# A change to a kernel

A Trainium2 kernel in Tile. Each change is traced through the code before it is run; then its result is given, and at the end why.

## The inputs

From the reference program:

~~~python
D_MODEL = 2048
BATCH = 1
SEQ = 256
DEPTH = 1
D_MIX = D_MODEL
D_MLSTM = D_MIX // 2
D_HGRN = D_MIX - D_MLSTM
M_HEADS = 4
M_DV = D_MLSTM // M_HEADS
M_DQK = M_DV // 2
H_HEADS = 8
H_DH = D_HGRN // H_HEADS
CONV_W = 4
CHUNK = 64
D_FF = int(math.ceil(8 * D_MODEL / 3 / 256)) * 256
N_MOD = 6
EPS = 1e-5
DEEPNORM_ALPHA = (2 * DEPTH) ** 0.25
DEEPNORM_BETA = (8 * DEPTH) ** -0.25
IN_COLS = (2 * M_HEADS * M_DQK,
           D_MLSTM,
           D_MLSTM,
           M_HEADS,
           M_HEADS,
           D_HGRN,
           D_HGRN,
           D_HGRN,
           D_HGRN)
D_IN = sum(IN_COLS)
SPLIT_IDX = tuple(int(s) for s in np.cumsum(IN_COLS)[:-1])
kernel_name = "hymba_mlstm_hgrn2_deepnorm_adaln"
_first_inputs = setup_inputs
_narrow_inputs = setup_inputs
~~~

The reference program's inputs, by name, type and shape:

~~~text
x: float32 [1, 256, 2048]
c: float32 [1, 2048]
w_mod: float32 [1, 2048, 12288]
b_mod: float32 [1, 12288]
w_in: float32 [1, 2048, 7176]
conv_w: float32 [1, 4, 1024]
conv_b: float32 [1, 1024]
b_igate: float32 [1, 4]
b_fgate: float32 [1, 4]
mlstm_norm_w: float32 [1, 1024]
hgrn_norm_w: float32 [1, 1024]
lb_logits: float32 [1, 1024]
w_out: float32 [1, 2048, 2048]
ln1_g: float32 [1, 2048]
ln1_b: float32 [1, 2048]
w_gate: float32 [1, 2048, 5632]
w_up: float32 [1, 2048, 5632]
w_down: float32 [1, 5632, 2048]
ln2_g: float32 [1, 2048]
ln2_b: float32 [1, 2048]
~~~

## The kernel

This version passes the check below. Parts that the changes do not touch are left out, as marked.

~~~python
import concourse.bass as bass
from concourse import mybir
F32 = mybir.dt.float32
F32R = mybir.dt.float32r
U8 = mybir.dt.uint8
AF = mybir.ActivationFunctionType
ALU = mybir.AluOpType
P = 128
T = 256
D = 2048
KT = D // P
DFF = 5632
FB = DFF // P
ALPHA = 2.0 ** 0.25
EPS = 1e-5
LEVELS = (2, 4, 8, 16, 32)
SECT = {"fq": 3080, "qk": 0, "i": 5128, "g": 6152, "v": 1024, "o": 2048}
GROUP_TILES = [("fq", 0), ("fq", 1), ("fq", 2), ("fq", 3), ("qk", 0), ("qk", 1), ("g", 0), ("g", 1), ("i", 0), ("i", 1), ("v", 0), ("v", 1)]
LATE = ("o",)
NG = 4
KG = KT // NG
PK = {}
_at = 0
for _n, _w in (("bmod", 96), ("cw", 32), ("cb", 8), ("mn", 8), ("hn", 8), ("lb", 8), ("l1g", 16), ("l1b", 16), ("l2g", 16), ("l2b", 16), ("big", 1), ("bfg", 1), ("c", 16)):
    PK[_n] = (_at, _at + _w)
    _at += _w
NPK = _at
NCST = 576
NMK = 384
PE_SECT = ()
DVE_SECT = ()
RATE = (0.3, 1.5, 1)
CFG = dict(big=12, med=9, wr=5, mr=3, wh=3, wl=3, s5=3, t=4)
def win_plan():
    plan = []
    for k in range(KG):
        for c in range(2):
            plan.append((k, 1, SECT["fq"] + 1024 * c, 1024))
    def four(k0, s, c0):
        if s in "iv":
            plan.extend([(k0, 2, c0, 512), (k0 + 2, 2, c0, 512)])
        else:
            plan.extend([(k0, 4, c0, 256), (k0, 4, c0 + 256, 256)])
    for g in range(NG):
        for s, i in GROUP_TILES[4 if g == 0 else 0 :]:
            four(g * KG, s, SECT[s] + 512 * i)
    for s in LATE:
        for i in range(2):
            for g in range(NG):
                four(g * KG, s, SECT[s] + 512 * i)
    return plan
def build(nc, tc, d):
    from contextlib import ExitStack
    with ExitStack() as ctx:
        cst = ctx.enter_context(tc.tile_pool(name="cst", bufs=1))
        wr = ctx.enter_context(tc.tile_pool(name="wr", bufs=CFG["wr"]))
        wh = ctx.enter_context(tc.tile_pool(name="wh", bufs=CFG["wh"]))
        wl = ctx.enter_context(tc.tile_pool(name="wl", bufs=CFG["wl"]))
        mr = ctx.enter_context(tc.tile_pool(name="mr", bufs=CFG["mr"]))
        big = ctx.enter_context(tc.tile_pool(name="big", bufs=CFG["big"]))
        med = ctx.enter_context(tc.tile_pool(name="med", bufs=CFG["med"]))
        sm = ctx.enter_context(tc.tile_pool(name="sm", bufs=2))
        psp = ctx.enter_context(tc.tile_pool(name="psp", bufs=8, space=bass.MemoryType.PSUM))
        cnt = [0]
        def A(dt=F32, n=2048, name="a"):
            cnt[0] += 1
            return big.tile([P, n], dt, tag="a", name=f"{name}{cnt[0]}")
        def M(n=1024, name="m"):
            cnt[0] += 1
            return med.tile([P, n], F32, tag="m", name=f"{name}{cnt[0]}")
        def ps():
            cnt[0] += 1
            return psp.tile([P, 512], F32, tag="ps", name=f"ps{cnt[0]}")
        def S(n, tag, p=P, bufs=None, dt=F32):
            cnt[0] += 1
            kw = {} if bufs is None else {"bufs": bufs}
            return sm.tile([p, n], dt, tag=tag, name=f"{tag}{cnt[0]}", **kw)
        sets = {AF.Exp: "natural_log_exp_and_others", AF.Ln: "natural_log_exp_and_others", AF.Silu: "silu_and_others", AF.Sigmoid: "sigmoid_and_others"}
        table = {"set": None, "load": None, "used": []}
        order = mybir.DependencyInfo(mybir.DependencyClass.NoSync, mybir.DependencyReason.DATA)
        def use_set(f):
            if table["set"] == sets[f]:
                return
            load = nc.scalar.preload_act_table_set(sets[f]).ins
            for i in table["used"]:
                tc.add_manual_dep(load, i.name, order, reason="table")
            table.update(set=sets[f], load=load, used=[])
        def act(out, in_, f, **kw):
            if f in sets:
                use_set(f)
            i = nc.scalar.activation(out, in_, f, **kw).ins
            if f in sets:
                tc.add_manual_dep(i, table["load"].name, order, reason="table")
                table["used"].append(i)
        tt = nc.vector.tensor_tensor
        ts = nc.vector.tensor_scalar
        stt = nc.vector.scalar_tensor_tensor
        mm = nc.tensor.matmul
        cb = A(name="cb")
        crow = M(name="crow")
        nc.sync.dma_start(crow[0:1], d["c"][:, 0:1024])
        nc.sync.dma_start(crow[64:65], d["c"][:, 1024:2048])
        pk = cst.tile([P, NPK], F32, name="pk")
        nc.sync.dma_start(pk, d["pk"])
        kc = cst.tile([P, NCST], F32, name="kc")
        mk = cst.tile([P, NMK], U8, name="mk")
        def pc(n, i=0, w=1):
            return pk[:, PK[n][0] + i : PK[n][0] + i + w]
        ident = kc[:, 0:128]
        eps = cst.tile([P, 1], F32, name="eps")
        nc.gpsimd.memset(eps, EPS)
        ones = {}
        for n in (128, 256, 768, 2048):
            ones[n] = cst.tile([P, P], F32, name=f"ones{n}")
            nc.gpsimd.memset(ones[n], 1.0 / n)
        one = cst.tile([P, P], F32, name="one1")
        nc.gpsimd.memset(one, 1.0)
        for i in range(4):
            o = ps()
            p0 = 64 * (i // 2)
            mm(o, one[p0 : p0 + 1, :], crow[p0 : p0 + 1, 512 * (i % 2) : 512 * (i % 2) + 512], start=True, stop=True)
            act(cb[:, 512 * i : 512 * i + 512], o, AF.Silu)
        init = cst.tile([P, 96], F32, name="init")
        nc.vector.tensor_copy(init, pc("bmod", 0, 96))
        for s in (1, 2, 4, 5):
            ts(init[:, 16 * s : 16 * s + 16], pc("bmod", 16 * s, 16), 1.0, None, ALU.add)
        ca = cst.tile([P, 16], F32, name="ca")
        act(ca, pc("c", 0, 16), AF.Silu)
        modc = cst.tile([P, 96], F32, name="modc")
        def mod(j):
            a = S(1, "ma", bufs=4)
            for w in range(2):
                t = mr.tile([P, 1024], F32, tag="m", name=f"m{j}_{w}")
                nc.sync.dma_start(t, d["wmod"][2 * j + w])
                i0, o = (init[:, j : j + 1], a) if w == 0 else (a, modc[:, j : j + 1])
                nc.vector.tensor_tensor_reduce(t, t, cb[:, 1024 * w : 1024 * w + 1024], 1.0, i0, ALU.mult, ALU.add, o)
                yield
        def run(gen):
            for _ in gen:
                pass
        def mod_pe(i, s):
            acc = psp.tile([P, 512], F32, tag="ps", name=f"mp{s}")
            for k in range(KT):
                for w in range(2):
                    t = mr.tile([P, 1024], F32, tag="m", name=f"mk{s}_{k}_{w}")
                    nc.sync.dma_start(t, d["wmk"][2 * (KT * i + k) + w])
                    for j in range(4):
                        q = slice(32 * j, 32 * j + 32)
                        mm(acc[q, T * w : T * w + T], ca[:, k : k + 1].broadcast_to([P, 32]), t[:, T * j : T * j + T], start=k == 0 and w == 0, stop=k == KT - 1, tile_position=(0, 32 * j), skip_group_check=True)
                    if k < KT - 1 or w == 0:
                        yield
            row = S(512, "s5", bufs=CFG["s5"])
            act(row, acc, AF.Copy)
            o = ps()
            for j in range(4):
                nc.tensor.transpose(o[:, P * j : P * j + P], row[:, P * j : P * j + P], ident)
            for w in range(2):
                for e in range(2):
                    c = slice(16 * s + 8 * w + e, 16 * s + 8 * w + 8, 2)
                    a = P * (2 * w + e)
                    tt(modc[:, c], o[:, a : a + P : 32], init[:, c], ALU.add)
            yield
        def col(s, k):
            return modc[:, 16 * s + k : 16 * s + k + 1]
        def wtile(src, n=2048, cut=1024):
            for a in range(0, n, cut):
                m = min(cut, n - a)
                cnt[0] += 1
                r = wr.tile([P, 1024], F32, tag="w", name=f"wr{cnt[0]}")
                nc.sync.dma_start(r[:, :m], src[a // cut][:, :m])
                h = wh.tile([P, 1024], F32R, tag="h", name=f"wh{cnt[0]}")
                act(h[:, :m], r[:, :m], AF.Copy)
                l = wl.tile([P, 1024], F32R, tag="l", name=f"wl{cnt[0]}")
                tt(l[:, :m], r[:, :m], h[:, :m].bitcast(F32), ALU.subtract)
                yield h, l
        def split(hi, lo, src):
            act(hi, src, AF.Copy)
            tt(lo, src, hi.bitcast(F32), ALU.subtract)
        def pair(n):
            return [A(F32R, name=f"{n}h{i}") for i in range(2)], [A(F32R, name=f"{n}l{i}") for i in range(2)]
        def kt(tiles, k):
            t = tiles[k // 8]
            return t[:, (k % 8) * T : (k % 8) * T + T]
        def gB(banks, h, l, nk, n, uh, ul, k0, first, last):
            for b in range(n // P):
                o = banks[b // 2][:, (b % 2) * T : (b % 2) * T + T]
                for k in range(nk):
                    wsl = slice(k * n + b * P, k * n + b * P + P)
                    st = first and k == 0 and b % 2 == 0
                    en = last and k == nk - 1
                    mm(o, h[:, wsl], kt(uh, k0 + k), start=st, stop=False, skip_group_check=True)
                    mm(o, h[:, wsl], kt(ul, k0 + k), start=False, stop=False, skip_group_check=True)
                    mm(o, l[:, wsl], kt(uh, k0 + k), start=False, stop=en, skip_group_check=True)
        def gA(banks, h, l, nk, n, uh, ul, k0, first, last):
            for t in range(2):
                o = banks[t][:, :n]
                for k in range(nk):
                    w = slice(k * n, k * n + n)
                    a = kt(uh, k0 + k)[:, t * P : t * P + P]
                    b = kt(ul, k0 + k)[:, t * P : t * P + P]
                    mm(o, a, h[:, w], start=first and k == 0, stop=False, skip_group_check=True)
                    mm(o, a, l[:, w], start=False, stop=False, skip_group_check=True)
                    mm(o, b, h[:, w], start=False, stop=last and k == nk - 1, skip_group_check=True)
        uh, ul = pair("u")
        xt = {}
        def make_u(k):
            u = S(T, "t", bufs=CFG["t"])
            if k % 4 == 0:
                xt["t"] = M(name="xT")
                nc.sync.dma_start(xt["t"], d["x"][k // 4])
            act(u, xt["t"][:, (k % 4) * T : (k % 4) * T + T], AF.Identity, scale=col(1, k), bias=col(0, k))
            split(kt(uh, k), kt(ul, k), u)
        acc = {"q": A(name="q"), "f": A(name="f"), "i": A(name="i"), "g": A(name="g"), "qk": A(name="qk"), "v": A(name="v")}
        def evac(g, s, i, b):
            if s == "fq":
                o = acc["q" if i < 4 else "f"][:, (i % 4) * 512 : (i % 4) * 512 + 512]
            elif s in "iv":
                o = acc[s][:, i[1] * 1024 + i[0] * 512 : i[1] * 1024 + i[0] * 512 + 512]
            else:
                o = acc[s][:, i * 512 : i * 512 + 512]
            if g == 0:
                act(o, b, AF.Copy)
            else:
                tt(o, b, o, ALU.add)
        wi = [0]
        def next_win():
            i = wi[0]
            wi[0] += 1
            return wtile(d["win"][i])
# ... lines 230 to 243 left out
        def four(s, banks, k0, first, last):
            for c, (h, l) in enumerate(next_win()):
                if s in "iv":
                    gA(banks, h, l, 2, 512, uh, ul, k0 + 2 * c, first and c == 0, last and c == 1)
                else:
                    gB(banks[c : c + 1], h, l, 4, 256, uh, ul, k0, first, last)
                yield c
        def group_tile(g, s, i):
            banks = [ps(), ps()]
            for c in four(s, banks, g * KG, True, True):
                if s not in "iv":
                    evac(g, s, 2 * i + c, banks[c])
                yield
            if s in "iv":
                for j in range(2):
                    evac(g, s, (i, j), banks[j])
        def full_k(s, i, out):
            banks = [ps(), ps()]
            for g in range(NG):
                for _ in four(s, banks, g * KG, g == 0, g == NG - 1):
                    yield
            for j, b in enumerate(banks):
                if s == "v":
                    act(out[:, j * 1024 + i * 512 : j * 1024 + i * 512 + 512], b, AF.Copy)
                else:
                    act(out[:, i * 1024 + j * 512 : i * 1024 + j * 512 + 512], b, AF.Copy)
        def kgroup(g):
            todo = []
            if g < NG - 1:
                for k in range((g + 1) * KG, (g + 2) * KG):
                    todo += [mod(16 + k), mod(k), k]
            tiles = GROUP_TILES[4:] if g == 0 else GROUP_TILES
            n, done, total = 0, 0, 5 * KG if todo else 0
            def more(upto):
                nonlocal done
                while done < upto:
                    if isinstance(todo[0], int):
                        make_u(todo.pop(0))
                        done += 1
                    elif next(todo[0], 0) is None:
                        done += 1
                    else:
                        todo.pop(0)
            for s, i in tiles:
                for _ in group_tile(g, s, i):
                    n += 1
                    more(total * n // (2 * len(tiles)))
                    yield s, i
        for g in range(NG - 1):
            run(kgroup(g))
        def v3(t, h=8):
            return t.rearrange("p (h t) -> p h t", h=h)
        lbt = S(32, "lbt", bufs=1)
        lb, lnm = lbt[:, 16:24], lbt[:, 24:32]
        yy = {}
        def lower_bound():
            e, pr = lbt[:, 0:8], lbt[:, 8:16]
            tt(e, pc("lb", 0, 8), pc("lb", 0, 8), ALU.subtract)
            act(e, e, AF.Exp)
            nc.vector.reciprocal(pr, e)
            tt(pr, pr, e, ALU.mult)
            tt(lb, pr, pr, ALU.subtract)
            act(lnm, lb, AF.Ln, scale=-1.0, bias=1.0)
        def hgrn(hf):
            W = 1024
            hs = slice(hf * W, hf * W + W)
            q, f, gg, iv = acc["q"][:, hs], acc["f"][:, hs], acc["g"][:, hs], acc["i"]
            t1 = M(name="t1")
            act(t1, f, AF.Abs)
            act(t1, t1, AF.Exp, scale=-1.0)
            act(t1, t1, AF.Ln, bias=1.0)
            ls = M(name="ls")
            stt(ls, f, 0.0, t1, ALU.min, ALU.subtract)
            t2 = M(name="t2")
            ts(t2, f, -1.0, 80.0, ALU.mult, ALU.min)
            act(t2, t2, AF.Exp)
            for h in range(4):
                sl = slice(h * T, h * T + T)
                act(t2[:, sl], t2[:, sl], AF.Ln, scale=lb[:, 4 * hf + h : 4 * hf + h + 1], bias=1.0)
            yield
            lf = M(name="lf")
            tt(lf, ls, t2, ALU.add)
            b = M(name="b")
            nc.vector.tensor_tensor_scan(b, rm, lf, 0.0, ALU.mult, ALU.add)
            yield
            for h in range(4):
                sl = slice(h * T, h * T + T)
                stt(ls[:, sl], ls[:, sl], lnm[:, 4 * hf + h : 4 * hf + h + 1], f[:, sl], ALU.add, ALU.subtract)
            kb = M(name="kb")
            tt(kb, ls, b, ALU.subtract)
            act(ls, ls, AF.Exp)
            kk = ls
            yield
            act(lf, lf, AF.Exp)
            tt(lf, q, lf, ALU.mult)
            yield
            cm = S(512, "cm", bufs=1)
            def blocks(l, r):
                o = ps()
                for i in range(8):
                    for j in range(2):
                        c = slice(i * P + 64 * j, i * P + 64 * j + 64)
                        mm(o[64 * j : 64 * j + 64, 64 * i : 64 * i + 64], l[:, c], r[:, c], start=True, stop=True, tile_position=(0, 64 * j), skip_group_check=True)
                return o
            def bc(ap):
                return ap.rearrange("p (o t) -> p o t", o=1).broadcast_to([P, 8, 64])
            c3 = cm.rearrange("p (i t) -> p i t", t=64)
            o = blocks(kk, q)
            tt(c3, o.rearrange("p (i t) -> p i t", t=64), bc(kc[:, 128:192]), ALU.mult)
            def merge(o, li):
                nc.vector.copy_predicated(c3, bc(mk[:, 64 * li : 64 * li + 64]), o.rearrange("p (i t) -> p i t", t=64))
            merge(blocks(kk, lf), 0)
            yield
            for li, c in enumerate(LEVELS):
                w = M(name="lv")
                n = W // (2 * c)
                def v(t, two, lo=0, hi=c):
                    return t.rearrange("p (n two c) -> p n two c", two=2, c=c)[:, :, two, lo:hi]
                ref = v(b, 0, c - 1, c).broadcast_to([P, n, c])
                tt(v(w, 0), v(kb, 0), ref, ALU.add)
                tt(v(w, 1), v(b, 1), ref, ALU.subtract)
                act(w, w, AF.Exp)
                tt(v(w, 1), v(w, 1), v(q, 1), ALU.mult)
                merge(blocks(w, w), li + 1)
                if c == 32:
                    AT = [M(768, name="AT") for _ in range(2)]
                    A4 = [t.rearrange("p (h s t) -> p h s t", h=2, s=3) for t in AT]
                    c4 = cm.rearrange("p (g h s t) -> p g h s t", g=2, h=2, s=2)
                    for e in range(2):
                        nc.gpsimd.memset(AT[e], 0.0)
                        for j in range(2):
                            pr = slice(64 * j, 64 * j + 64)
                            act(A4[e][pr, :, 0:3:2, 64 * j : 64 * j + 64], c4[pr, e], AF.Copy)
                yield
            ke = M(name="ke")
            qe = M(name="qe")
            c4 = lambda t: t.rearrange("p (h c t) -> p h c t", h=4, c=4)
            for c in range(3):
                tt(c4(ke)[:, :, c, :], c4(kb)[:, :, c, :], c4(b)[:, :, c, 63:64].broadcast_to([P, 4, 64]), ALU.add)
            act(c4(ke)[:, :, 0:3, :], c4(ke)[:, :, 0:3, :], AF.Exp)
            act(c4(qe)[:, :, 1:4, :], c4(b)[:, :, 1:4, :], AF.Exp)
            e3 = S(8, "eb").rearrange("p (h c) -> p h c", h=4)
            nc.vector.tensor_copy(e3, c4(qe)[:, :, 1:3, 63])
            tt(c4(qe)[:, :, 1:4, :], c4(qe)[:, :, 1:4, :], c4(q)[:, :, 1:4, :], ALU.mult)
            yield
            o = ps()
            for i in range(8):
                a = i * P
                mm(o[0:64, 64 * i : 64 * i + 64], ke[:, a : a + 64], qe[:, a + 64 : a + 128], start=True, stop=True, skip_group_check=True)
            for e in range(2):
                act(A4[e][0:64, :, 0:3:2, 64:128], o[0:64, T * e : T * e + T].rearrange("p (h s t) -> p h s t", h=2, s=2), AF.Copy)
            tt(c4(ke)[:, :, 0, :], c4(ke)[:, :, 0, :], e3[:, :, 0:1].broadcast_to([P, 4, 64]), ALU.mult)
            tt(c4(qe)[:, :, 3, :], c4(qe)[:, :, 3, :], e3[:, :, 1:2].broadcast_to([P, 4, 64]), ALU.mult)
            o = ps()
            for i in range(4):
                a = i * T
                mm(o[:, P * i : P * i + P], ke[:, a : a + P], qe[:, a + P : a + T], start=True, stop=True, skip_group_check=True)
            for e in range(2):
                act(A4[e][:, :, 1, :], o[:, T * e : T * e + T].rearrange("p (h t) -> p h t", h=2), AF.Copy)
            yield
            for hp in range(2):
                o = ps()
                for j in range(2):
                    h = 2 * hp + j
                    vc = (4 * hf + h) * P
                    mm(o[:, j * T : j * T + T], iv[:, vc : vc + P], AT[hp][:, j * 384 : j * 384 + 256], start=j == 0, stop=False, skip_group_check=True)
                    mm(o[:, j * T + P : j * T + T], iv[:, 1024 + vc : 1024 + vc + P], AT[hp][:, j * 384 + 256 : j * 384 + 384], start=False, stop=True, skip_group_check=True)
                sq = S(512, "s5", bufs=CFG["s5"])
                act(sq, o, AF.Square)
                m = ps()
                mm(m, ones[128], sq, start=True, stop=True)
                rs = S(512, "s5", bufs=CFG["s5"])
# ... lines 416 to 423 left out
        def gates():
            raw = M(576, name="wg")
            nc.sync.dma_start(raw, d["wg"])
            h = wh.tile([P, 1024], F32R, tag="h", name="wgh")[:, :576]
            l = wl.tile([P, 1024], F32R, tag="l", name="wgl")[:, :576]
            split(h, l, raw)
            o = ps()
            for k in range(KT):
                w = slice(36 * k, 36 * k + 36)
                mm(o[:36, :T], h[:, w], kt(uh, k), start=k == 0, stop=False, skip_group_check=True)
                mm(o[:36, :T], h[:, w], kt(ul, k), start=False, stop=False, skip_group_check=True)
                mm(o[:36, :T], l[:, w], kt(uh, k), start=False, stop=k == KT - 1, skip_group_check=True)
            r0, r1 = M(name="grow")[:4], M(name="grow")[:4]
            row = lambda i: (r0 if i < 4 else r1)[:, (i % 4) * T : (i % 4) * T + T]
            act(row(0), o[:4, :T], AF.Identity, bias=pc("big")[:4])
            act(row(1), o[32:36, :T], AF.Identity, bias=pc("bfg")[32:36])
            act(row(2), row(1), AF.Abs)
            act(row(2), row(2), AF.Exp, scale=-1.0)
            act(row(2), row(2), AF.Ln, bias=1.0)
            stt(row(1), row(1), 0.0, row(2), ALU.min, ALU.subtract)
            nc.gpsimd.memset(row(3), 1.0)
            nc.vector.tensor_tensor_scan(row(4), row(3), row(1), 0.0, ALU.mult, ALU.add)
            tt(row(0), row(0), row(4), ALU.subtract)
            nc.vector.tensor_tensor_scan(row(5), row(3), row(0), 0.0, ALU.mult, ALU.max)
            tt(row(4), row(4), row(5), ALU.add)
            ts(row(6), row(5), -1.0, None, ALU.mult)
            act(row(7), row(4), AF.Exp, scale=-1.0)
            o = ps()
            for t in range(2):
                nc.tensor.transpose(o[:, 4 * t : 4 * t + 4], row(0)[:, t * P : t * P + P], ident[:4, :4])
            a = S(8, "acol", bufs=1)
            act(a, o[:, :8], AF.Copy)
            gt["a"], gt["rows"] = a, r1[:, 2 * T : 4 * T]
        def conv():
            x = acc["qk"]
            for b in range(8):
                o = b * T
                y = S(T, "t", bufs=CFG["t"])
                act(y, x[:, o : o + T], AF.Identity, scale=pc("cw", 24 + b), bias=pc("cb", b))
                for j in (2, 1, 0):
                    s = 3 - j
                    stt(y[:, s:], x[:, o : o + T - s], pc("cw", 8 * j + b), y[:, s:], ALU.mult, ALU.add)
                act(x[:, o : o + T], y, AF.Silu)
                if b % 2:
                    yield
        def mlstm_p():
            qk = acc["qk"]
            gt["pr"] = A(name="pr")
            for h in range(4):
                q = qk[:, h * T : h * T + T]
                k = qk[:, 1024 + h * T : 1024 + h * T + T]
                pr = gt["pr"][:, 384 * h : 384 * h + 384]
                bm = ps()
                mm(bm[:, :T], ident[:4, h : h + 1].broadcast_to([4, P]), gt["rows"][:, :T], start=True, stop=True)
                tt(pr[:, 0:T], bm[:, 0:T], kc[:, 192 : 192 + T], ALU.add)
                tt(pr[:, T:], bm[:, P:T], kc[:, 192 + T : 192 + T + P], ALU.add)
                act(pr[:, 0:T], pr[:, 0:T], AF.Exp, bias=gt["a"][:, h : h + 1])
                act(pr[:, T:], pr[:, T:], AF.Exp, bias=gt["a"][:, 4 + h : 5 + h])
                s = ps()
                mm(s[:, 0:T], k[:, 0:P], q, start=True, stop=True, skip_group_check=True)
                mm(s[:, T : T + P], k[:, P:T], q[:, P:T], start=True, stop=True, skip_group_check=True)
                stt(pr, s[:, :384], P ** -0.5, pr, ALU.mult, ALU.mult)
                yield
        def b2(ap):
            return ap.rearrange("p (o t) -> p o t", o=1).broadcast_to([P, 2, T])
        def d3(t):
            return t.rearrange("p (o t) -> p o t", o=2)
        def mlstm_n():
            gt["hm"] = acc["qk"]
            for h in range(4):
                pr = gt["pr"][:, 384 * h : 384 * h + 384]
                hh = gt["hm"][:, 512 * h : 512 * h + 512]
                dn = ps()
                mm(dn[:, 0:T], one, pr[:, 0:T], start=True, stop=False, skip_group_check=True)
                mm(dn[:, P:T], one, pr[:, T : T + P], start=False, stop=True, skip_group_check=True)
                mm(dn[:, T:], ident[:4, h : h + 1].broadcast_to([4, P]), gt["rows"][:, T:], start=False, stop=True, skip_group_check=True)
                nm = ps()
                for j in range(2):
                    c = h * T + j * P
                    mm(nm[:, j * T : j * T + T], V[:, c : c + P], pr[:, 0:T], start=j == 0, stop=False, skip_group_check=True)
                    mm(nm[:, j * T + P : j * T + T], V[:, 1024 + c : 1024 + c + P], pr[:, T : T + P], start=False, stop=True, skip_group_check=True)
                em = S(T, "t", bufs=CFG["t"])
                act(em, dn[:, 0:T], AF.Abs)
                tt(em, dn[:, T:], em, ALU.max)
                nc.vector.reciprocal(em, em)
                tt(d3(hh), d3(nm), b2(em), ALU.mult)
                yield
                mu = ps()
                mm(mu[:, :T], ones[256], hh[:, :T], start=True, stop=False, skip_group_check=True)
                mm(mu[:, :T], ones[256], hh[:, T:], start=False, stop=True, skip_group_check=True)
                tt(d3(hh), d3(hh), b2(mu[:, :T]), ALU.subtract)
                sq = S(512, "s5", bufs=CFG["s5"])
                act(sq, hh, AF.Square)
                mm(mu[:, T:], ones[256], sq[:, :T], start=False, stop=False, skip_group_check=True)
                mm(mu[:, T:], ones[256], sq[:, T:], start=False, stop=True, skip_group_check=True)
                rs = S(T, "t", bufs=CFG["t"])
                act(rs, mu[:, T:], AF.Ln, bias=eps)
                act(rs, rs, AF.Exp, scale=-0.5)
                tt(d3(hh), d3(hh), b2(rs), ALU.mult)
                yield
        def hgrn_f():
            yy["h1"], yy["l1"] = A(F32R, name="yh"), A(F32R, name="yl")
            for i in range(0, 2048, 512):
                split(yy["h1"][:, i : i + 512], yy["l1"][:, i : i + 512], acc["q"][:, i : i + 512])
        def mlstm_f():
            yy["h0"], yy["l0"] = A(F32R, name="yh"), A(F32R, name="yl")
            for b in range(8):
                o = slice(b * T, b * T + T)
                stt(gt["hm"][:, o], gt["hm"][:, o], pc("mn", b), O[:, o], ALU.mult, ALU.mult)
                if b % 2:
                    o = slice(b * T - T, b * T + T)
                    split(yy["h0"][:, o], yy["l0"][:, o], gt["hm"][:, o])
        def step(gen):
            return next(gen, 0) is None
        from itertools import chain
        gt["x"] = 0
        rm = M(name="rm")
        nc.gpsimd.memset(rm, 1.0)
        nc.gpsimd.memset(rm.rearrange("p (c t) -> p c t", t=64)[:, :, 0:1], 0.0)
        modq = chain(*[mod_pe(PE_SECT.index(s), s) if s in PE_SECT else chain(*[mod(16 * s + k) for k in range(16)]) for s in (2, 4)])
        credit = [0.0]
        def mods_some(a):
            credit[0] += a
            while credit[0] >= 1:
                credit[0] -= 1
                next(modq, 0)
        hg = chain(hgrn(0), hgrn(1))
        def ml_early():
            yield from mlstm_p()
        me = ml_early()
        for s, i in kgroup(NG - 1):
            mods_some(RATE[0])
            if s == "qk" and "silu" not in gt:
                gt["silu"] = 1
                act(acc["q"], acc["q"], AF.Silu)
                lower_bound()
                gates()
            if s != "fq":
                step(hg)
            if s == "i" and "silu" in gt:
                del gt["silu"]
                for _ in conv():
                    pass
                act(acc["g"], acc["g"], AF.Silu)
            if s in "iv":
                step(me)
        V = acc["v"]
        while step(me):
            pass
        mn = mlstm_n()
        O = A(name="o")
# ... lines 575 to 588 left out
        def next_wo():
            i = wo[0]
            wo[0] += 1
            return wtile(d["wo"][i])
# ... lines 593 to 598 left out
        def b8(ap, n=8):
            return ap.rearrange("p (o t) -> p o t", o=1).broadcast_to([P, n, T])
        class Norm:
            def __init__(self, z, base, gcol, dve):
                self.z, self.base, self.gcol, self.dve = z, base, gcol, dve
                self.todo = []
                self.n = 0
# ... lines 606 to 617 left out
            def tick(self):
                for f in self.todo:
                    f()
                self.todo = []
            def total(self, o, n, tiles, first=True, last=True):
                if self.dve and len(tiles) > 2:
                    a = S(T, "t", bufs=CFG["t"])
                    tt(a, tiles[0], tiles[1], ALU.add)
                    for t in tiles[2:]:
                        tt(a, a, t, ALU.add)
                    tiles = [a]
                for i, t in enumerate(tiles):
                    mm(o, ones[n], t, start=first and i == 0, stop=last and i == len(tiles) - 1, skip_group_check=True)
            def shift(self):
                s = ps()
                self.total(s[:, :T], 768, [kt(self.z, k) for k in range(6)])
                self.sh = M(T, name="nsh")
                act(self.sh, s[:, :T], AF.Copy)
            def shifted(self):
                for t in (self.z[0], self.base[1]):
                    for i in range(0, 2048, 512):
                        v = v3(t[:, i : i + 512], 2)
                        tt(v, v, b8(self.sh, 2), ALU.subtract)
            def sums(self, b):
# ... lines 642 to 668 left out
                for i, x in enumerate(two + qs):
                    mm(self.ss[:, :T], ones[2048], x, start=(b == 0 or self.dve) and i == 0, stop=b == 14 and x is qs[1], skip_group_check=True)
            def done(self):
                mu = M(T, name="nmu")
                act(mu, self.mu[:, :T], AF.Copy)
                rs = M(T, name="nrs")
                act(rs, self.mu[:, :T], AF.Square)
                tt(rs, self.ss[:, :T], rs, ALU.subtract)
                act(rs, rs, AF.Ln, bias=eps)
                act(rs, rs, AF.Exp, scale=-0.5)
                return mu, rs
# ... lines 680 to 692 left out
        mu, rs = n1.done()
        use_set(AF.Silu)
        u2h, u2l = pair("w")
        sc = cst.tile([P, 64], F32, name="sc")
# ... lines 697 to 700 left out
        ts(Ag, pc("l1g", 0, 16), ALPHA, None, ALU.mult)
        ts(Ab, pc("l1b", 0, 16), ALPHA, None, ALU.mult)
        def make_u2(k):
            run(mod(48 + k))
            zk = kt(z, k)
            tt(zk, zk, mu, ALU.subtract)
            tt(zk, zk, rs, ALU.mult)
            u = S(T, "t", bufs=CFG["t"])
            act(u, zk, AF.Identity, scale=Ac[:, k : k + 1], bias=col(3, k))
            split(kt(u2h, k), kt(u2l, k), u)
        HB = FB // 2
        mods = list(range(80, 96))
        n2 = None
        wd = 0
        for half in range(2):
            hh = [A(F32R, name="hh") for _ in range(3)]
            hl = [A(F32R, name="hl") for _ in range(3)]
            def swi(j, bank):
                s = S(T, "t", bufs=CFG["t"])
                act(s, bank[:, 0:T], AF.Silu)
                tt(s, s, bank[:, T : 2 * T], ALU.mult)
                split(kt(hh, j), kt(hl, j), s)
            j0 = 0
            if half == 0:
                j0 = 8
                banks = [ps() for _ in range(8)]
                for k in range(KT):
                    make_u2(k)
                    for w, (h, l) in enumerate(wtile(d["wf"][k])):
                        for j in range(8):
                            o = banks[j][:, w * T : w * T + T]
# ... lines 732 to 772 left out
        mu, rs = n2.done()
        for k in range(0, KT, 2):
# ... lines 775 to 779 left out
            for j in range(2):
                act(o[:, j * T : j * T + T], zz[:, j * T : j * T + T], AF.Identity, scale=pc("l2g", k + j), bias=pc("l2b", k + j))
            nc.sync.dma_start(d["out"][:, k * T : k * T + 512], o)
def lay(x, c, w_mod, b_mod, w_in, conv_w, conv_b, b_igate, b_fgate, mlstm_norm_w, hgrn_norm_w, lb_logits, w_out, ln1_g, ln1_b, w_gate, w_up, w_down, ln2_g, ln2_b):
    import numpy as np
    def tile(w, k0, nk, c0, n):
        return w[k0 * P : (k0 + nk) * P, c0 : c0 + n].reshape(nk, P, n).transpose(1, 0, 2).reshape(P, nk * n)
    def cols(v):
        return v.reshape(-1, P).T
    def few(v, at):
        return np.concatenate([np.zeros((at, 1), np.float32), v.reshape(-1, 1), np.zeros((P - at - v.size, 1), np.float32)])
    wm, wi, wo, wg, wu, wd = w_mod[0], w_in[0], w_out[0], w_gate[0], w_up[0], w_down[0]
    a = {}
    a["c"] = c.reshape(1, D)
    a["wmod"] = np.ascontiguousarray(wm.T).reshape(96, P, 2, 1024).transpose(0, 2, 1, 3).reshape(192, P, 1024)
    a["wmk"] = np.concatenate([wm[:, s * D : s * D + D].reshape(KT, P, 2, 1024).transpose(0, 2, 1, 3).reshape(2 * KT, P, 1024) for s in PE_SECT] or [wm[:1, :1].reshape(1, 1, 1)])
    a["x"] = x[0].T.reshape(4, 4, P, T).transpose(0, 2, 1, 3).reshape(4, P, 1024)
    a["pk"] = np.concatenate(
        [cols(b_mod), cols(conv_w), cols(conv_b), cols(mlstm_norm_w), cols(hgrn_norm_w), cols(lb_logits), cols(ln1_g), cols(ln1_b), cols(ln2_g), cols(ln2_b), few(b_igate, 0), few(b_fgate, 32), cols(c)],
        axis=1,
    )
    pl = win_plan()
    a["win"] = np.stack([np.concatenate([tile(wi, *p), tile(wi, *q)], axis=1) for p, q in zip(pl[::2], pl[1::2])])
    z = np.zeros((D, 28), np.float32)
    a["wg"] = tile(np.concatenate([wi[:, 3072:3076], z, wi[:, 3076:3080]], axis=1), 0, KT, 0, 36)
    a["wo"] = np.stack([tile(wo, 8 - 8 * part, 8, 1024 * half + 256 * i, 256) for half in range(2) for part in range(2) for i in range(4)])
    a["wf"] = np.stack([np.concatenate([tile(wg, k, 1, 0, 1024), tile(wu, k, 1, 0, 1024)], axis=1) for k in range(KT)])
    a["wg2"] = np.stack([tile(w, 0, KT, j * P, P) for j in range(8, FB) for w in (wg, wu)])
    a["wd"] = np.stack([np.concatenate([tile(wd, 22 * half + k0, nk, j * P, 256)] + [np.zeros((P, 512), np.float32)] * (nk == 6), axis=1) for half in range(2) for j in range(0, KT, 2) for k0, nk in ((0, 8), (8, 8), (16, 6))])
    kc = np.zeros((P, NCST), np.float32)
    s = np.arange(P)
# ... lines 811 to 816 left out
    mk = np.zeros((P, NMK), np.float32)
# ... lines 818 to 824 left out
def kernel(**inputs):
# ... lines 826 to 831 left out
    d = {k: nc.dram_tensor(f"in_{k}", v.shape, mybir.dt.from_np(v.dtype), kind="ExternalInput").ap() for k, v in arrays.items()}
    d["out"] = nc.dram_tensor("out_0", (P, KT * T), F32, kind="ExternalOutput").ap()
# ... lines 834 to 839 left out
~~~

## The check

Each version is built for the chip and then run in the instruction-level simulator with its race detector on. The run must end, and the outputs must be finite and agree with the reference within bounds. A version can fail by a data race, a semaphore race, a deadlock, NaN or inf, wrong values, a read of memory that it has not written, or a refusal by the build. The simulator fills memory that was never written with NaN and refuses most reads of bytes that still belong to an earlier tile. Tile gives a tile its slot at its first write; tiles of one tag take their slots in the order in which the code first writes them, while other ready work may be reordered; a deadlock over slots is found when the kernel is built.

## Change 1, to the kernel above

~~~diff
--- before.py
+++ after.py
@@ -29,8 +29,8 @@
 NMK = 384
 PE_SECT = ()
 DVE_SECT = ()
-RATE = (0.3, 1.5, 1)
-CFG = dict(big=12, med=9, wr=5, mr=3, wh=3, wl=3, s5=3, t=4)
+RATE = (0.25, 0.6, 0.5)
+CFG = dict(big=11, med=10, wr=4, mr=2, wh=3, wl=3, s5=3, t=4, cm=2)
 def win_plan():
     plan = []
     for k in range(KG):
@@ -65,9 +65,9 @@
         def A(dt=F32, n=2048, name="a"):
             cnt[0] += 1
             return big.tile([P, n], dt, tag="a", name=f"{name}{cnt[0]}")
-        def M(n=1024, name="m"):
+        def M(n=1024, name="m", dt=F32):
             cnt[0] += 1
-            return med.tile([P, n], F32, tag="m", name=f"{name}{cnt[0]}")
+            return med.tile([P, n], dt, tag="m", name=f"{name}{cnt[0]}")
         def ps():
             cnt[0] += 1
             return psp.tile([P, 512], F32, tag="ps", name=f"ps{cnt[0]}")
@@ -96,7 +96,7 @@
         ts = nc.vector.tensor_scalar
         stt = nc.vector.scalar_tensor_tensor
         mm = nc.tensor.matmul
-        cb = A(name="cb")
+        cb = [M(name="cb") for _ in range(2)]
         crow = M(name="crow")
         nc.sync.dma_start(crow[0:1], d["c"][:, 0:1024])
         nc.sync.dma_start(crow[64:65], d["c"][:, 1024:2048])
@@ -119,7 +119,7 @@
             o = ps()
             p0 = 64 * (i // 2)
             mm(o, one[p0 : p0 + 1, :], crow[p0 : p0 + 1, 512 * (i % 2) : 512 * (i % 2) + 512], start=True, stop=True)
-            act(cb[:, 512 * i : 512 * i + 512], o, AF.Silu)
+            act(cb[i // 2][:, 512 * (i % 2) : 512 * (i % 2) + 512], o, AF.Silu)
         init = cst.tile([P, 96], F32, name="init")
         nc.vector.tensor_copy(init, pc("bmod", 0, 96))
         for s in (1, 2, 4, 5):
@@ -129,36 +129,33 @@
         modc = cst.tile([P, 96], F32, name="modc")
         def mod(j):
             a = S(1, "ma", bufs=4)
+            t = mr.tile([P, 2048], F32, tag="m", name=f"m{j}")
+            nc.sync.dma_start(t, d["wmod"][j])
             for w in range(2):
-                t = mr.tile([P, 1024], F32, tag="m", name=f"m{j}_{w}")
-                nc.sync.dma_start(t, d["wmod"][2 * j + w])
                 i0, o = (init[:, j : j + 1], a) if w == 0 else (a, modc[:, j : j + 1])
-                nc.vector.tensor_tensor_reduce(t, t, cb[:, 1024 * w : 1024 * w + 1024], 1.0, i0, ALU.mult, ALU.add, o)
-                yield
+                x = t[:, 1024 * w : 1024 * w + 1024]
+                nc.vector.tensor_tensor_reduce(x, x, cb[w], 1.0, i0, ALU.mult, ALU.add, o)
+            yield
         def run(gen):
             for _ in gen:
                 pass
         def mod_pe(i, s):
             acc = psp.tile([P, 512], F32, tag="ps", name=f"mp{s}")
             for k in range(KT):
-                for w in range(2):
-                    t = mr.tile([P, 1024], F32, tag="m", name=f"mk{s}_{k}_{w}")
-                    nc.sync.dma_start(t, d["wmk"][2 * (KT * i + k) + w])
-                    for j in range(4):
-                        q = slice(32 * j, 32 * j + 32)
-                        mm(acc[q, T * w : T * w + T], ca[:, k : k + 1].broadcast_to([P, 32]), t[:, T * j : T * j + T], start=k == 0 and w == 0, stop=k == KT - 1, tile_position=(0, 32 * j), skip_group_check=True)
-                    if k < KT - 1 or w == 0:
-                        yield
+                t = mr.tile([P, 2048], F32, tag="m", name=f"mk{s}_{k}")
+                nc.sync.dma_start(t, d["wmk"][KT * i + k])
+                for j in range(4):
+                    mm(acc[32 * j : 32 * j + 32, :], ca[:, k : k + 1].broadcast_to([P, 32]), t[:, 512 * j : 512 * j + 512], start=k == 0, stop=k == KT - 1, tile_position=(0, 32 * j), skip_group_check=True)
+                if k < KT - 1:
+                    yield
             row = S(512, "s5", bufs=CFG["s5"])
             act(row, acc, AF.Copy)
             o = ps()
             for j in range(4):
                 nc.tensor.transpose(o[:, P * j : P * j + P], row[:, P * j : P * j + P], ident)
-            for w in range(2):
-                for e in range(2):
-                    c = slice(16 * s + 8 * w + e, 16 * s + 8 * w + 8, 2)
-                    a = P * (2 * w + e)
-                    tt(modc[:, c], o[:, a : a + P : 32], init[:, c], ALU.add)
+            for j in range(4):
+                c = slice(16 * s + j, 16 * s + 16, 4)
+                tt(modc[:, c], o[:, P * j : P * j + P : 32], init[:, c], ALU.add)
             yield
         def col(s, k):
             return modc[:, 16 * s + k : 16 * s + k + 1]
@@ -179,6 +176,8 @@
         def pair(n):
             return [A(F32R, name=f"{n}h{i}") for i in range(2)], [A(F32R, name=f"{n}l{i}") for i in range(2)]
         def kt(tiles, k):
+            if len(tiles) > 2:
+                return tiles[k]
             t = tiles[k // 8]
             return t[:, (k % 8) * T : (k % 8) * T + T]
         def gB(banks, h, l, nk, n, uh, ul, k0, first, last):
@@ -273,7 +272,7 @@
                 for k in range((g + 1) * KG, (g + 2) * KG):
                     todo += [mod(16 + k), mod(k), k]
             tiles = GROUP_TILES[4:] if g == 0 else GROUP_TILES
-            n, done, total = 0, 0, 5 * KG if todo else 0
+            n, done, total = 0, 0, 3 * KG if todo else 0
             def more(upto):
                 nonlocal done
                 while done < upto:
@@ -294,7 +293,7 @@
         def v3(t, h=8):
             return t.rearrange("p (h t) -> p h t", h=h)
         lbt = S(32, "lbt", bufs=1)
-        lb, lnm = lbt[:, 16:24], lbt[:, 24:32]
+        lb, oml = lbt[:, 16:24], lbt[:, 24:32]
         yy = {}
         def lower_bound():
             e, pr = lbt[:, 0:8], lbt[:, 8:16]
@@ -303,68 +302,54 @@
             nc.vector.reciprocal(pr, e)
             tt(pr, pr, e, ALU.mult)
             tt(lb, pr, pr, ALU.subtract)
-            act(lnm, lb, AF.Ln, scale=-1.0, bias=1.0)
+            ts(oml, lb, -1.0, 1.0, ALU.mult, ALU.add)
         def hgrn(hf):
             W = 1024
             hs = slice(hf * W, hf * W + W)
             q, f, gg, iv = acc["q"][:, hs], acc["f"][:, hs], acc["g"][:, hs], acc["i"]
-            t1 = M(name="t1")
-            act(t1, f, AF.Abs)
-            act(t1, t1, AF.Exp, scale=-1.0)
-            act(t1, t1, AF.Ln, bias=1.0)
-            ls = M(name="ls")
-            stt(ls, f, 0.0, t1, ALU.min, ALU.subtract)
-            t2 = M(name="t2")
-            ts(t2, f, -1.0, 80.0, ALU.mult, ALU.min)
-            act(t2, t2, AF.Exp)
+            kk = M(name="kk")
+            act(kk, f, AF.Sigmoid, scale=-1.0)
+            act(f, f, AF.Sigmoid)
             for h in range(4):
                 sl = slice(h * T, h * T + T)
-                act(t2[:, sl], t2[:, sl], AF.Ln, scale=lb[:, 4 * hf + h : 4 * hf + h + 1], bias=1.0)
+                g = 4 * hf + h
+                ts(f[:, sl], f[:, sl], oml[:, g : g + 1], lb[:, g : g + 1], ALU.mult, ALU.add)
+                ts(kk[:, sl], kk[:, sl], oml[:, g : g + 1], None, ALU.mult)
             yield
-            lf = M(name="lf")
-            tt(lf, ls, t2, ALU.add)
-            b = M(name="b")
-            nc.vector.tensor_tensor_scan(b, rm, lf, 0.0, ALU.mult, ALU.add)
-            yield
-            for h in range(4):
-                sl = slice(h * T, h * T + T)
-                stt(ls[:, sl], ls[:, sl], lnm[:, 4 * hf + h : 4 * hf + h + 1], f[:, sl], ALU.add, ALU.subtract)
-            kb = M(name="kb")
-            tt(kb, ls, b, ALU.subtract)
-            act(ls, ls, AF.Exp)
-            kk = ls
-            yield
-            act(lf, lf, AF.Exp)
-            tt(lf, q, lf, ALU.mult)
-            yield
-            cm = S(512, "cm", bufs=1)
+            cm = S(512, "cm", bufs=CFG["cm"])
             def blocks(l, r):
                 o = ps()
                 for i in range(8):
                     for j in range(2):
                         c = slice(i * P + 64 * j, i * P + 64 * j + 64)
                         mm(o[64 * j : 64 * j + 64, 64 * i : 64 * i + 64], l[:, c], r[:, c], start=True, stop=True, tile_position=(0, 64 * j), skip_group_check=True)
-                return o
+                return o.rearrange("p (i t) -> p i t", t=64)
             def bc(ap):
                 return ap.rearrange("p (o t) -> p o t", o=1).broadcast_to([P, 8, 64])
             c3 = cm.rearrange("p (i t) -> p i t", t=64)
-            o = blocks(kk, q)
-            tt(c3, o.rearrange("p (i t) -> p i t", t=64), bc(kc[:, 128:192]), ALU.mult)
-            def merge(o, li):
-                nc.vector.copy_predicated(c3, bc(mk[:, 64 * li : 64 * li + 64]), o.rearrange("p (i t) -> p i t", t=64))
-            merge(blocks(kk, lf), 0)
-            yield
-            for li, c in enumerate(LEVELS):
-                w = M(name="lv")
+            tt(c3, blocks(kk, q), bc(kc[:, 128:192]), ALU.mult)
+            G = q
+            tt(G, q, f, ALU.mult)
+            AT = A4 = None
+            for li, c in enumerate((1, 2, 4, 8, 16, 32, 64)):
+                if c < 64:
+                    nc.vector.copy_predicated(c3, bc(mk[:, 64 * li : 64 * li + 64]), blocks(kk, G))
+                else:
+                    o = ps()
+                    for i in range(8):
+                        a = i * P
+                        mm(o[0:64, 64 * i : 64 * i + 64], kk[:, a : a + 64], G[:, a + 64 : a + 128], start=True, stop=True, skip_group_check=True)
+                    for e in range(2):
+                        act(A4[e][0:64, :, 0:3:2, 64:128], o[0:64, T * e : T * e + T].rearrange("p (h s t) -> p h s t", h=2, s=2), AF.Copy)
                 n = W // (2 * c)
-                def v(t, two, lo=0, hi=c):
-                    return t.rearrange("p (n two c) -> p n two c", two=2, c=c)[:, :, two, lo:hi]
-                ref = v(b, 0, c - 1, c).broadcast_to([P, n, c])
-                tt(v(w, 0), v(kb, 0), ref, ALU.add)
-                tt(v(w, 1), v(b, 1), ref, ALU.subtract)
-                act(w, w, AF.Exp)
-                tt(v(w, 1), v(w, 1), v(q, 1), ALU.mult)
-                merge(blocks(w, w), li + 1)
+                d3 = f.rearrange("p (n two c) -> p n two c", two=2, c=c)[:, :, :, 0]
+                k4 = kk.rearrange("p (n two c) -> p n two c", two=2, c=c)
+                g4 = G.rearrange("p (n two c) -> p n two c", two=2, c=c)
+                tt(k4[:, :, 0, :], k4[:, :, 0, :], d3[:, :, 1:2].broadcast_to([P, n, c]), ALU.mult)
+                tt(g4[:, :, 1, :], g4[:, :, 1, :], d3[:, :, 0:1].broadcast_to([P, n, c]), ALU.mult)
+                if c < 64:
+                    tt(d3[:, :, 0], d3[:, :, 0], d3[:, :, 1], ALU.mult)
+                yield
                 if c == 32:
                     AT = [M(768, name="AT") for _ in range(2)]
                     A4 = [t.rearrange("p (h s t) -> p h s t", h=2, s=3) for t in AT]
@@ -374,30 +359,10 @@
                         for j in range(2):
                             pr = slice(64 * j, 64 * j + 64)
                             act(A4[e][pr, :, 0:3:2, 64 * j : 64 * j + 64], c4[pr, e], AF.Copy)
-                yield
-            ke = M(name="ke")
-            qe = M(name="qe")
-            c4 = lambda t: t.rearrange("p (h c t) -> p h c t", h=4, c=4)
-            for c in range(3):
-                tt(c4(ke)[:, :, c, :], c4(kb)[:, :, c, :], c4(b)[:, :, c, 63:64].broadcast_to([P, 4, 64]), ALU.add)
-            act(c4(ke)[:, :, 0:3, :], c4(ke)[:, :, 0:3, :], AF.Exp)
-            act(c4(qe)[:, :, 1:4, :], c4(b)[:, :, 1:4, :], AF.Exp)
-            e3 = S(8, "eb").rearrange("p (h c) -> p h c", h=4)
-            nc.vector.tensor_copy(e3, c4(qe)[:, :, 1:3, 63])
-            tt(c4(qe)[:, :, 1:4, :], c4(qe)[:, :, 1:4, :], c4(q)[:, :, 1:4, :], ALU.mult)
-            yield
-            o = ps()
-            for i in range(8):
-                a = i * P
-                mm(o[0:64, 64 * i : 64 * i + 64], ke[:, a : a + 64], qe[:, a + 64 : a + 128], start=True, stop=True, skip_group_check=True)
-            for e in range(2):
-                act(A4[e][0:64, :, 0:3:2, 64:128], o[0:64, T * e : T * e + T].rearrange("p (h s t) -> p h s t", h=2, s=2), AF.Copy)
-            tt(c4(ke)[:, :, 0, :], c4(ke)[:, :, 0, :], e3[:, :, 0:1].broadcast_to([P, 4, 64]), ALU.mult)
-            tt(c4(qe)[:, :, 3, :], c4(qe)[:, :, 3, :], e3[:, :, 1:2].broadcast_to([P, 4, 64]), ALU.mult)
             o = ps()
             for i in range(4):
                 a = i * T
-                mm(o[:, P * i : P * i + P], ke[:, a : a + P], qe[:, a + P : a + T], start=True, stop=True, skip_group_check=True)
+                mm(o[:, P * i : P * i + P], kk[:, a : a + P], G[:, a + P : a + T], start=True, stop=True, skip_group_check=True)
             for e in range(2):
                 act(A4[e][:, :, 1, :], o[:, T * e : T * e + T].rearrange("p (h t) -> p h t", h=2), AF.Copy)
             yield
@@ -505,8 +470,8 @@
                 em = S(T, "t", bufs=CFG["t"])
                 act(em, dn[:, 0:T], AF.Abs)
                 tt(em, dn[:, T:], em, ALU.max)
-                nc.vector.reciprocal(em, em)
-                tt(d3(hh), d3(nm), b2(em), ALU.mult)
+                act(em, em, AF.Square)
+                act(hh, nm, AF.Copy)
                 yield
                 mu = ps()
                 mm(mu[:, :T], ones[256], hh[:, :T], start=True, stop=False, skip_group_check=True)
@@ -517,7 +482,8 @@
                 mm(mu[:, T:], ones[256], sq[:, :T], start=False, stop=False, skip_group_check=True)
                 mm(mu[:, T:], ones[256], sq[:, T:], start=False, stop=True, skip_group_check=True)
                 rs = S(T, "t", bufs=CFG["t"])
-                act(rs, mu[:, T:], AF.Ln, bias=eps)
+                stt(rs, em, EPS, mu[:, T:], ALU.mult, ALU.add)
+                act(rs, rs, AF.Ln)
                 act(rs, rs, AF.Exp, scale=-0.5)
                 tt(d3(hh), d3(hh), b2(rs), ALU.mult)
                 yield
@@ -537,9 +503,6 @@
             return next(gen, 0) is None
         from itertools import chain
         gt["x"] = 0
-        rm = M(name="rm")
-        nc.gpsimd.memset(rm, 1.0)
-        nc.gpsimd.memset(rm.rearrange("p (c t) -> p c t", t=64)[:, :, 0:1], 0.0)
         modq = chain(*[mod_pe(PE_SECT.index(s), s) if s in PE_SECT else chain(*[mod(16 * s + k) for k in range(16)]) for s in (2, 4)])
         credit = [0.0]
         def mods_some(a):
@@ -547,7 +510,13 @@
             while credit[0] >= 1:
                 credit[0] -= 1
                 next(modq, 0)
-        hg = chain(hgrn(0), hgrn(1))
+        def both(a, b):
+            for _ in a:
+                yield
+                next(b, 0)
+                yield
+            yield from b
+        hg = both(hgrn(0), hgrn(1))
         def ml_early():
             yield from mlstm_p()
         me = ml_early()
@@ -557,6 +526,8 @@
                 gt["silu"] = 1
                 act(acc["q"], acc["q"], AF.Silu)
                 lower_bound()
+                step(hg)
+                step(hg)
                 gates()
             if s != "fq":
                 step(hg)
@@ -713,8 +684,11 @@
         n2 = None
         wd = 0
         for half in range(2):
-            hh = [A(F32R, name="hh") for _ in range(3)]
-            hl = [A(F32R, name="hl") for _ in range(3)]
+            hh, hl = [], []
+            for n in (2048, 2048, 1024, 512):
+                for x in (hh, hl):
+                    t = A(F32R, name="h") if n == 2048 else M(n, name="h", dt=F32R)
+                    x += [t[:, i : i + T] for i in range(0, n, T)]
             def swi(j, bank):
                 s = S(T, "t", bufs=CFG["t"])
                 act(s, bank[:, 0:T], AF.Silu)
@@ -791,8 +765,8 @@
     wm, wi, wo, wg, wu, wd = w_mod[0], w_in[0], w_out[0], w_gate[0], w_up[0], w_down[0]
     a = {}
     a["c"] = c.reshape(1, D)
-    a["wmod"] = np.ascontiguousarray(wm.T).reshape(96, P, 2, 1024).transpose(0, 2, 1, 3).reshape(192, P, 1024)
-    a["wmk"] = np.concatenate([wm[:, s * D : s * D + D].reshape(KT, P, 2, 1024).transpose(0, 2, 1, 3).reshape(2 * KT, P, 1024) for s in PE_SECT] or [wm[:1, :1].reshape(1, 1, 1)])
+    a["wmod"] = np.ascontiguousarray(wm.T).reshape(96, P, D)
+    a["wmk"] = np.concatenate([wm[:, s * D : s * D + D].reshape(KT, P, D) for s in PE_SECT] or [wm[:1, :1].reshape(1, 1, 1)])
     a["x"] = x[0].T.reshape(4, 4, P, T).transpose(0, 2, 1, 3).reshape(4, P, 1024)
     a["pk"] = np.concatenate(
         [cols(b_mod), cols(conv_w), cols(conv_b), cols(mlstm_norm_w), cols(hgrn_norm_w), cols(lb_logits), cols(ln1_g), cols(ln1_b), cols(ln2_g), cols(ln2_b), few(b_igate, 0), few(b_fgate, 32), cols(c)],
~~~

### Trace

1. Hunks in order.
- `RATE`, `CFG`: big 12→11, med 9→10, wr 5→4, mr 3→2, new cm=2.
- `M` takes a dtype.
- `cb`: one "a" tile becomes two "m" tiles; the Silu writes `cb[i // 2]`.
- `mod`: one [P,2048] `mr` tile, two reduces, one yield. `mod_pe` rewritten.
- `kt`: direct index for lists longer than 2.
- `kgroup`: total 5·KG→3·KG.
- `lnm`→`oml`.
- `hgrn`: sigmoid gates, in-place products on `kk`, `G` (= `q`), `f`; `cm` gets 2 slots; `kb`, `b`, `ke`, `qe` removed.
- `mlstm_n`: `em` squared, read after the yield.
- `rm` removed; `both` interleaves the halves; two extra `step(hg)` before `gates()`.
- FFN: `hh`, `hl` become lists of 256-column views on tags "a" and "m".
- `lay`: `wmod`, `wmk` rows of 2048.

2. Space per partition. Old: big 96 + med 36 + wr 20 + mr 12 + wh 12 + wl 12 = 188 KiB. New: 88 + 40 + 16 + 16 + 12 + 12 = 184 KiB; `cm` adds 2 KiB, "eb" goes. The total falls.

3. `mod`. `wmod[j]` is row block j of `wm.T`, 2048 wide; half w meets `cb[w]`, which holds c[1024w:1024w+1024] from trips i = 2w, 2w+1. Layouts agree. `PE_SECT = ()`, so `mod_pe` never runs. In `more`, each k now yields counts 1+1+1 = 3; `total` = 12 is reached at n = 2·len(tiles), with the last `make_u`. `todo` does not run dry. Lines 230 to 243 use `run` or similar and are left out.

4. `kt`. `uh`, `ul`, `u2h`, `z` have 2 tiles and keep the old path. `hh` gets 8+8+4+2 = 22 views = HB, so `kt(hh, 21)` is the last view of the 512 tile. The consumers in lines 732 to 772 are left out.

5. Does the product tree give the reference decay? `kk` = σ(−f), multiplied by (1−lb) only afterwards, is written before `act(f, f, AF.Sigmoid)`, both on ScalarE, ordered by Tile's WAR tracking. Then f = lb + (1−lb)σ(f), G = q·f. Level c=1: key s even, query s+1, weight k_s·q_t·f_t, mask 0, as the old `merge(blocks(kk, lf), 0)`. After it, first-half keys take the second half's product `d3[:, :, 1:2]`, second-half queries take `d3[:, :, 0:1]`, and `d3[:, :, 0]` becomes the product of the block. At c=2 `d3` picks positions 0 and 2 of each 4, the products just stored. At c=32, li=5, mask columns 320:384 = NMK, the same mask as old `li + 1` = 5. At c=64, n=8: keys hold the suffix product inside their chunk, queries the prefix; the update extends both to 128 for the last matmul `kk[:, a : a + P]`, `G[:, a + P : a + T]`. The arithmetic matches. The diagonal `blocks(kk, q)` reads `q` before `tt(G, q, f)` overwrites it, a tracked WAR.

6. `AT`. It is created after the yield of c=32, after the last merge into `cm`, and before the c=64 body uses `A4`. The memset covers all 768 columns. `cm` has two slots for two live halves.

7. How far does `hg` run inside the last group? Yields per half: 1 after the gates, 7 levels, 1 after the final matmul, making 9; the tenth step is the `iv` matmul. `both` alternates: call 2n−1 is step n of half 0, call 2n step n of half 1. The loop yields twice per tile: 8 "fq" yields without steps, then qk0 (2), qk1, g0, g1, i0, i1, v0, v1, 16 yields with `step(hg)`. The first qk yield adds 2 calls. The branch that runs `conv` deletes "silu" at the first "i" yield, and no "qk" follows. Total: 18 calls, so each half ends exactly at step 9. The `iv` read is call 19, after the loop, when group 3's evacuation of `acc["i"]` (written after the last yield of each i tile) is complete. One call more would still follow i1's evacuation. `acc["q"]` and `acc["f"]` are complete at the first qk yield, since "fq" tiles evacuate before their yields, and the Silu of q precedes call 1. `gg` is read after step 9, later than `act(acc["g"], ..., AF.Silu)`; that Silu at the first "i" yield follows g1's evacuation.

8. Tag "m", 10 slots. In the last group `crow` and `xT` are dead. Live: `cb`×2, `kk`×2; `gates` adds `raw`, `r0`, `r1` (7). `raw` and `r0` die in `gates`; `r1` lives to `mlstm_n`. `AT` arrives at step 8 (calls 15, 16): 2+2+1+4 = 9. No overflow. In the FFN: `cb`×2 (mods 48.., 80..95), `mu`, `rs`, possibly `nsh`, four h tiles: 9 at most in half 0. In half 1 the four new tiles wait only on half 0's readers, issued earlier. `n2` adds `sh` and `nacc`, then `nmu`, `nrs`, once n1's pair and `cb` are dead: 4+4 = 8 at most.

9. Tag "a", 11 slots without `cb`: old code had 12 with `cb` live until the last mod, so 11 for everything else in both versions. The mixer phase keeps its allocations: u 4, acc 6, `pr` 1 = 11; `O` comes next and needs a release. `acc["f"]` is now last touched at c=64, calls 15 and 16, inside the loop, and `mlstm_p` (first step at the first "i" yield) takes the eleventh slot. So `acc["f"]` is free before `O`. The FFN needs 4 h tiles instead of 6. Lines 575 to 588 are left out.

10. PSUM and tables. Each `blocks` bank is consumed by the enclosing `tt` or `copy_predicated` before any yield; nothing is held across steps. Each matmul has `start=True, stop=True` on disjoint columns, and the Trainium skill, PSUM — Partial Sum Buffer, states that a first matmul clears bits and not data. Sigmoid is in `sets`; `use_set` chains the loads in program order: sigmoid for calls 1 and 2, then the exp set in `gates`.

11. `mlstm_n`. Old: normalise nm/em with eps. New: (nm−mu)/sqrt(var + EPS·em²), algebraically equal as em > 0. `stt(rs, em, EPS, mu[:, T:], ...)` has one PSUM input, legal on VectorE. `em` is now held across a yield in tag "t" (4 slots) until `rs`: two live tiles of its own. Any other "t" users between the two steps would have to sit in left-out lines 416 to 423 and 575 to 588; printed users free their tile within their own step. Overflow: em ≥ exp(−m); em² passes fp32 only for em above about 1.8e19, which gate values of ordinary size do not reach. `act(hh, nm, AF.Copy)` writes `acc["qk"]` after `mlstm_p` has drained through `while step(me)`.

12. Weighing. No certain fault appears. The riskiest new access is the `iv` matmul under faster stepping, closed by the count of 18 calls against `yield` nine. Residual risks are slot deadlock on "t" or "m" in left-out lines, and accuracy of the Sigmoid table against the bounds. The forecast is a pass.

Verdict before the run: it passes the check (chance of passing: 66 in 100).

### Result

The version passed the check.

## Why change 1 passed

A near version deadlocked:

~~~text
DeadlockException: Deadlock detected!
Tile hl483_5541 (needed by I-7955, InstTensorTensor from kernel.py::175) is waiting for a slot of tag 'a' of pool 'big' (bufs=11); all of that tag's slots are held by hh478_5536, hh479_5537, hh480_5538, hl481_5539, hl482_5540, wh0474_5526, wh1475_5527, wl0476_5528, wl1477_5529, z401_4386, z402_4387.
Tile t657_8455 (needed by I-8456, InstActivation from kernel.py::91) is waiting for a slot of tag 't' of pool 'sm' (bufs=4); all of that tag's slots are held by t633_7951, t639_8077, t645_8203, t651_8329.
[cut]
~~~

From that version to this one (the hunks that bear on the fault; 6 others are left out):

~~~diff
--- before.py
+++ after.py
@@ -177,4 +177,6 @@
             return [A(F32R, name=f"{n}h{i}") for i in range(2)], [A(F32R, name=f"{n}l{i}") for i in range(2)]
         def kt(tiles, k):
+            if len(tiles) > 2:
+                return tiles[k]
             t = tiles[k // 8]
             return t[:, (k % 8) * T : (k % 8) * T + T]
@@ -691,6 +685,9 @@
         wd = 0
         for half in range(2):
-            hh = [A(F32R, name="hh") for _ in range(3)]
-            hl = [A(F32R, name="hl") for _ in range(3)]
+            hh, hl = [], []
+            for n in (2048, 2048, 1024, 512):
+                for x in (hh, hl):
+                    t = A(F32R, name="h") if n == 2048 else M(n, name="h", dt=F32R)
+                    x += [t[:, i : i + T] for i in range(0, n, T)]
             def swi(j, bank):
                 s = S(T, "t", bufs=CFG["t"])
~~~

The tightest place is tag "a" after `big` falls from 12 to 11. The rule comes from the code and the message: tiles of one tag that must be live together cannot exceed `bufs`, or the build finds a deadlock.

In the FFN's first half, `z` (2 tiles) and `pair("w")` (4 tiles) stay live, leaving 5 slots. The near version kept `hh = [A(F32R, name="hh") for _ in range(3)]` and the same for `hl`: 6 tiles, 12 in all. Its message lists exactly 11 holders: hh478 to hh480, hl481, hl482, wh0474, wh1475, wl0476, wl1477, z401, z402, while `hl483_5541` waits. `kt(hl, j)` reaches that third tile at j = 16. The `w` tiles are still needed for the second half, and the h tiles likely wait on the down projection (left-out lines), so nothing frees. The "t" wait is likely downstream. The passing kernel had the same six tiles, protected by `big=12`, which implies `cb` was released by then (not run). No program was built, so nothing reached a chip.

This version has `A(F32R, name="h") if n == 2048 else M(n, name="h", dt=F32R)`: 4 "a" tiles, 2+4+4 = 10 ≤ 11. The last 6 of the 22 views move to four "m" tiles, indexed through `if len(tiles) > 2: return tiles[k]`.

The trace in hindsight. Step 9 decided it: "The FFN needs 4 h tiles instead of 6", though the sum 2+4+4 = 10 of 11 was not formed and step 12 ranked the `iv` matmul first.

Step 9 is right that `cb` lives until the last mod, but false in "so 11 for everything else in both versions": the near message shows six h tiles plus `w` and `z` need 12, which the old FFN met with `big=12`; once `cb` is dead, the limit for the rest fell from 12 to 11. Step 10 is inexact in "on disjoint columns": in `blocks` the matmuls for j = 0 and j = 1 write the same columns `64 * i : 64 * i + 64` on different partition halves, so the outputs are disjoint by partition there; the conclusion stands.

Steps 3, 4, 8, 9 and 11 rested partly on left-out lines. The result settles the slot doubts on "t" and "m", and Sigmoid accuracy in the simulator only.

To carry over. When a change lowers a pool's `bufs`, list the tiles of that tag live together in every phase, the late FFN phase included, and add them up against the new limit. Moving one tile off the tag pays for the lost slot only in phases where that tile was still live.
